# A change to a kernel

A Trainium2 kernel in Tile for eight cores. Each change is traced through the code before it is run; then its result is given, and at the end why.

## The inputs

From the reference program:

~~~python
D_MODEL = 1024
BATCH = 1
SEQ = 1024
DEPTH = 1
HEAD_DIM = 64
MIX_WIDTH = D_MODEL
A_WIDTH = MIX_WIDTH // 2
B_WIDTH = MIX_WIDTH - A_WIDTH
A_HEADS = A_WIDTH // HEAD_DIM
B_HEADS = B_WIDTH // (2 * HEAD_DIM)
DIL_PATTERNS = ((128, 1), (512, 4), (2048, 16))
BAND_BLOCK = 128
Q_BLOCK = 128
N_EXPERTS = 32
TOP_K = 4
D_FF = D_MODEL
SWIGLU_LIMIT = 7.0
SWIGLU_ALPHA = 1.702
MOE_BLOCK = 128
RMS_EPS = 1e-6
ATTN_SCALE = HEAD_DIM ** -0.5
IN_SIZES = (A_WIDTH, A_WIDTH, A_WIDTH, B_WIDTH, B_WIDTH, B_WIDTH)
IN_WIDTH = sum(IN_SIZES)
IN_SPLITS = tuple(int(v) for v in np.cumsum(IN_SIZES)[:-1])
kernel_name = 'hymba_style_dilated_diffattn_moe_block'
_drawn_inputs = setup_float32
def setup_float32(seed: int = 0) -> dict:
    key = jax.random.key(0)
    ks = jax.random.split(key, 24)
    def nrm(k, shape, scale):
        return jax.random.normal(k, shape, jnp.float32) * scale
    def gain(k, shape):
        return 1.0 + nrm(k, shape, 0.05)
    L = DEPTH
    return {
        'x': nrm(ks[0], (BATCH, SEQ, D_MODEL), 1.0),
        'c': nrm(ks[1], (BATCH, D_MODEL), 1.0),
        'w_ada': nrm(ks[2], (L, D_MODEL, 6 * D_MODEL), 0.5 * D_MODEL ** -0.5),
        'b_ada': nrm(ks[3], (L, 6 * D_MODEL), 0.02),
        'norm1_g': gain(ks[4], (L, D_MODEL)),
        'w_in': nrm(ks[5], (L, D_MODEL, IN_WIDTH), D_MODEL ** -0.5),
        'a_q_norm_g': gain(ks[6], (L, HEAD_DIM)),
        'a_k_norm_g': gain(ks[7], (L, HEAD_DIM)),
        'b_q_norm_g': gain(ks[8], (L, HEAD_DIM)),
        'b_k_norm_g': gain(ks[9], (L, HEAD_DIM)),
        'lambda_q1': nrm(ks[10], (L, HEAD_DIM), 0.1),
        'lambda_k1': nrm(ks[11], (L, HEAD_DIM), 0.1),
        'lambda_q2': nrm(ks[12], (L, HEAD_DIM), 0.1),
        'lambda_k2': nrm(ks[13], (L, HEAD_DIM), 0.1),
        'diff_norm_g': gain(ks[14], (L, 2 * HEAD_DIM)),
        'w_out': nrm(ks[15], (L, MIX_WIDTH, D_MODEL), MIX_WIDTH ** -0.5),
        'norm2_g': gain(ks[16], (L, D_MODEL)),
        'w_router': nrm(ks[17], (L, D_MODEL, N_EXPERTS), D_MODEL ** -0.5),
        'b_router': nrm(ks[18], (L, N_EXPERTS), 0.01),
        'w_gate_up': nrm(ks[19], (L, N_EXPERTS, D_MODEL, 2 * D_FF), D_MODEL ** -0.5),
        'b_gate_up': nrm(ks[20], (L, N_EXPERTS, 2 * D_FF), 0.01),
        'w_down': nrm(ks[21], (L, N_EXPERTS, D_FF, D_MODEL), D_FF ** -0.5),
        'b_down': nrm(ks[22], (L, N_EXPERTS, D_MODEL), 0.01),
    }
def setup_float32(seed=0):
    import zlib
    import numpy as np
    out = dict(_drawn_inputs(seed))
    spreads = {}
    factors = {'norm1_g': 3.248,
     'a_q_norm_g': 8.0,
     'a_k_norm_g': 8.0,
     'b_q_norm_g': 5.846,
     'b_k_norm_g': 5.38,
     'lambda_q1': 200.0,
     'lambda_q2': 72.592,
     'diff_norm_g': 4.256,
     'b_router': 15.411,
     'b_gate_up': 40.199,
     'b_down': 48.97,
     'norm2_g': 3.112,
     'lambda_k2': 8.0}
    for name, (base, spread) in spreads.items():
        noise = np.random.default_rng([zlib.crc32(name.encode()), seed]).standard_normal(out[name].shape)
        drawn = base * np.exp(spread * noise) if base else spread * noise
        out[name] = jnp.asarray(drawn.astype(out[name].dtype))
    for name, factor in factors.items():
        out[name] = (out[name] * factor).astype(out[name].dtype)
    return out
def setup_inputs():
    return {k: jnp.asarray(v).astype(jnp.bfloat16) for k, v in setup_float32(0).items()}
~~~

## The kernel

This version passes the check below. Parts that the changes do not touch are left out, as marked.

~~~python
import numpy as np
from concourse import mybir
import concourse.bass as bass
from concourse.kernels.custom_comms import mesh
G8 = [list(range(8))]
BF = mybir.dt.bfloat16
F16 = mybir.dt.float16
F32 = mybir.dt.float32
I32 = mybir.dt.int32
AF = mybir.ActivationFunctionType
OP = mybir.AluOpType
AX = mybir.AxisListType
ET = mybir.EngineType
NEG = -60000.0
CAP = 256
def input_shard_spec():
    ax = ("core_a", "core_b", "hbm")
    return {
        "w_ada": (None, None, ax),
        "b_ada": (None, ax),
        "w_gate_up": (None, ax, None, None),
        "b_gate_up": (None, ax, None),
        "w_down": (None, ax, None, None),
    }
def host_tables():
    i = np.arange(128)
    u = np.arange(1024)
    def lnc(d):
        c = (d >= 0) * ((d <= 128) * 1.0 + ((d % 4 == 0) & (d <= 512)) + (d % 16 == 0))
        return np.where(c > 0, np.log(np.maximum(c, 1)), NEG)
    def caus(d):
        return np.where(d >= 0, 0.0, NEG)
    t = {}
    t["tabA"] = lnc(i[:, None] - (u[None, :] - 896)).astype(np.float16)
    tb = []
    for par in range(2):
        tb.append(caus(par * 128 + i[:, None] - (u[None, :] - 768)))
    t["tabB"] = np.stack(tb).astype(np.float16)
    sl = []
    for r in range(8):
        sa = 2.0 ** -(r + 1)
        sb = 2.0 ** -(2 * (r // 2 + 1))
        sl.append(np.stack([sa * u, sb * u, sb * u])[None])
    t["slrow"] = np.stack(sl).astype(np.float16)
    t["identh"] = np.eye(128).astype(np.float16)
    tri = (i[:, None] < i[None, :]).astype(np.float16)
    t["tri"] = tri
    return t
def kernel(tc, ins, outs):
    nc = tc.nc
    out = outs[0]
    pid = nc.partition_id()
    par = pid % 2
    T = {k: nc.inline_tensor(v, name="ct_" + k) for k, v in host_tables().items()}
    import contextlib
    es = contextlib.ExitStack()
    with es:
        dp = es.enter_context(tc.tile_pool(name="dram", bufs=1, space=bass.MemoryType.DRAM))
        cp = es.enter_context(tc.sbuf_pool(name="const", bufs=1))
        wp = es.enter_context(tc.sbuf_pool(name="wts", bufs=1))
        pools = {}
        def after(a, b):
            tc.add_manual_dep(a.ins, b.ins.name, mybir.DependencyInfo(mybir.DependencyClass.NoSync, mybir.DependencyReason.SCHED_ONLY), reason="issue order")
        phase = contextlib.ExitStack()
        es.enter_context(phase)
        def set_psum(**kw):
            phase.close()
            pools.clear()
            for k, n in kw.items():
                pools[k] = phase.enter_context(tc.tile_pool(name="ps" + k, bufs=n, space=bass.MemoryType.PSUM, reuse_waits="tile"))
        def pA(shape, dt=F32):
            return pools["A"].tile(shape, dt, name="pa", tag="pa")
        def pB(shape, dt=F32):
            return pools["B"].tile(shape, dt, name="pb", tag="pb")
        def pP(shape, dt=F32):
            return pools["P"].tile(shape, dt, name="pp", tag="pp")
        def pS(shape, dt=F32):
            return pools["S"].tile(shape, dt, name="psm", tag="psm")
        def pX(shape, dt=F32):
            return pools["X"].tile(shape, dt, name="px", tag="px")
        set_psum(P=2, X=1, B=1, S=2, T=1, O=1)
        def pT1(shape, dt=F16):
            return pools["T"].tile(shape, dt, name="pt1", tag="pt1")
        def pO(shape, dt=F32):
            return pools["O"].tile(shape, dt, name="po", tag="po")
        mm = nc.tensor.matmul
        V, S, GP = nc.vector, nc.scalar, nc.gpsimd
        hall = dp.tile([1024, 1024], F16, name="hall")
        parts = [dp.tile([1280, 512], BF, name="part%d" % h) for h in range(2)]
        identh = cp.tile([128, 128], F16, name="identh")
        identb = cp.tile([128, 128], BF, name="identb")
        tri = cp.tile([128, 128], F16, name="tri")
        eps = cp.tile([128, 1], F32, name="eps")
        ones16 = cp.tile([128, 128], F16, name="ones16")
        vrow = cp.tile([128, 128], BF, name="vrow")
        vcol = cp.tile([128, 32], F32, name="vcol")
        vc2 = cp.tile([128, 80], F32, name="vc2")
        gateB = cp.tile([128, 2, 1024], F16, name="gateB")
        x2 = cp.tile([128, 1024], F32, name="x2")
        modc = cp.tile([128, 48], F32, name="modc")
        G2 = cp.tile([128, 8], F32, name="G2")
        V.memset(eps[:], 1e-6)
        V.memset(ones16[:], 1.0)
        vrow2 = cp.tile([128, 128], BF, name="vrow2")
        nc.sync.dma_start(out=identh[:], in_=T["identh"][:, :])
        nc.sync.dma_start(out=vrow[0:8, :], in_=ins["c"][0].rearrange("(a b) -> a b", b=128))
        for nm, r0, n in [("b_ada", 24, 6), ("norm1_g", 8, 8), ("norm2_g", 16, 8)]:
            nc.scalar.dma_start(out=vrow[r0:r0 + n, :], in_=ins[nm][0].rearrange("(a b) -> a b", b=128))
        V.memset(vrow2[:], 0.0)
        nc.gpsimd.dma_start(out=vrow2[0:1, :], in_=ins["diff_norm_g"][0:1, :])
        for k, nm in enumerate(["a_q_norm_g", "a_k_norm_g", "b_q_norm_g", "b_k_norm_g", "lambda_q1", "lambda_k1", "lambda_q2", "lambda_k2"]):
            nc.gpsimd.dma_start(out=vrow2[1 + k:2 + k, 0:64], in_=ins[nm][0:1, :])
        nc.gpsimd.dma_start(out=vrow2[16:80, :], in_=ins["b_gate_up"][0].rearrange("e (a b) -> (e a) b", b=128))
        ap = es.enter_context(contextlib.ExitStack())
        at = ap.enter_context(tc.sbuf_pool(name="att", bufs=1))
        at2 = ap.enter_context(tc.sbuf_pool(name="att2", bufs=2))
        e0 = ap.enter_context(tc.sbuf_pool(name="xw", bufs=1))
        e1s = ap.enter_context(contextlib.ExitStack())
        e1 = e1s.enter_context(tc.sbuf_pool(name="early", bufs=1))
        wada = e1.tile([128, 8, 768], BF, name="wada", tag="r2")
        wsrc = ins["w_ada"][0].rearrange("(k p) n -> p k n", p=128)
        for h in range(2):
            nc.sync.dma_start(out=wada[:, 4 * h:4 * h + 4, :], in_=wsrc[:, 4 * h:4 * h + 4, :])
        wq = []
        def wload(out, in_, lim=3):
            d = nc.sync.dma_start(out=out, in_=in_)
            if len(wq) >= lim:
                tc.add_manual_dep(d.ins, wq[-lim].ins.name, mybir.DependencyInfo(mybir.DependencyClass.Sync, mybir.DependencyReason.DATA), reason="few loads in flight")
            wq.append(d)
            return d
        xw = e0.tile([128, 8, 1024], BF, name="xw", tag="xw")
        xsb = xw
        xsrc = ins["x"][0].rearrange("(t p) d -> p t d", p=128)
        wload(xsb[:, 0:2, :], xsrc[:, 0:2, :])
        wraw = e1.tile([128, 8, 576], BF, name="wraw")
        wi = ins["w_in"][0].rearrange("(k p) n -> p k n", p=128)
        hB = pid // 2
        wload(wraw[:, :, 0:64], wi[:, :, bass.ds(pid * 64, 64)], 2)
        wload(wraw[:, :, 64:128], wi[:, :, bass.ds(pid * 64 + 512, 64)], 2)
        wload(wraw[:, :, 256:320], wi[:, :, bass.ds(pid * 64 + 1024, 64)], 2)
        wload(wraw[:, :, 128:256], wi[:, :, bass.ds(hB * 128 + 2048, 128)], 2)
        wload(wraw[:, :, 320:448], wi[:, :, bass.ds(hB * 128 + 2560, 128)], 2)
        wload(wraw[:, :, 448:576], wi[:, :, bass.ds(hB * 128 + 1536, 128)], 2)
        wload(xsb[:, 2:4, :], xsrc[:, 2:4, :], 2)
        kT = at.tile([128, 3, 1024], F16, name="kT")
        V.memset(kT[64:128, :, :], 0.0)
        wload(out=kT[64:65, :, :], in_=T["slrow"][bass.ds(pid, 1), 0, :, :])
        tabA = at.tile([128, 1024], F16, name="tabA")
        tabB = at.tile([128, 1024], F16, name="tabB")
        wload(out=tabA[:], in_=T["tabA"][:, :])
        wload(out=tabB[:], in_=T["tabB"][bass.ds(par, 1), :, :].rearrange("o p n -> p (o n)"))
        wload(out=tri[:], in_=T["tri"][:, :])
        gu_t, dn_t = {}, {}
        def load_gu(e, pool, tag, src=None):
            gu = pool.tile([128, 8, 2048], BF, name="gu", tag=tag)
            gs = ins["w_gate_up"][0, e if src is None else src].rearrange("(k p) n -> p k n", p=128)
            ld = wload if src is None else (lambda o, i, lim=3: nc.sync.dma_start(out=o, in_=i))
            for h in range(8):
                ld(gu[:, h, :], gs[:, h, :])
            gu_t[e] = gu
        def load_dn(e, pool, tag, lim=3, src=None):
            dn = pool.tile([128, 8, 1024], BF, name="dn", tag=tag)
            ds_ = ins["w_down"][0, e if src is None else src].rearrange("(k p) n -> p k n", p=128)
            ld = wload if src is None else (lambda o, i, lim=3: nc.sync.dma_start(out=o, in_=i))
            for h in range(4):
                ld(dn[:, 2 * h:2 * h + 2, :], ds_[:, 2 * h:2 * h + 2, :], lim)
            dn_t[e] = dn
        bdn = cp.tile([32, 1024], BF, name="bdn")
        wr = cp.tile([128, 8, 32], BF, name="wr")
        wload(out=wr[:], in_=ins["w_router"][0].rearrange("(k p) n -> p k n", p=128))
        brr = cp.tile([1, 32], BF, name="brr")
        wload(out=brr[:], in_=ins["b_router"][0:1, :])
        wload(out=bdn[:], in_=ins["b_down"][0])
        xmine = cp.tile([128, 1024], BF, name="xmine")
        wload(out=xmine[:], in_=ins["x"][0, bass.ds(pid * 128, 128), :])
        for h in range(2, 4):
            wload(xsb[:, 2 * h:2 * h + 2, :], xsrc[:, 2 * h:2 * h + 2, :])
        load_gu(0, wp, "gu0")
        dn_t[0] = wp.tile([128, 8, 1024], BF, name="dn", tag="dn0")
        gu_t[1] = wp.tile([128, 8, 2048], BF, name="gu", tag="gu1")
        pieces = []
        for h in range(4):
            pieces.append((dn_t[0][:, 2 * h:2 * h + 2, :], ins["w_down"][0, 0].rearrange("(k p) n -> p k n", p=128)[:, 2 * h:2 * h + 2, :]))
        for h in range(8):
            pieces.append((gu_t[1][:, h, :], ins["w_gate_up"][0, 1].rearrange("(k p) n -> p k n", p=128)[:, h, :]))
        wosrc = ins["w_out"][0].rearrange("(k p) n -> p k n", p=128)
        def loads(t):
            wload(xw[:, t, :], wosrc[:, t, :])
            for _ in range(1 + t % 2 if t < 7 else 3):
                if pieces:
                    wload(*pieces.pop(0))
        msch = contextlib.ExitStack()
        V.tensor_copy(identb[:], identh[:])
        qTa = at.tile([128, 1024], F16, name="qTa")
        qTb = at.tile([128, 2, 512], F16, name="qTb")
        vA = at.tile([128, 8, 64], F16, name="vA")
        vB = at.tile([128, 8, 128], F16, name="vB")
# ... lines 198 to 201 left out
        ones32 = at.tile([128, 128], F32, name="ones32")
# ... lines 203 to 206 left out
        sc = at.tile([128, 8], F32, name="sc")
# ... lines 208 to 210 left out
        V.tensor_tensor(out=sc[:], in0=sc[:], in1=vcol[:, 0:8], op=OP.mult)
        c2 = at.tile([128, 8, 2], F16, name="c2")
        V.tensor_copy(c2[:, :, 0], sc[:])
        V.tensor_tensor(out=c2[:, :, 1], in0=sc[:], in1=c2[:, :, 0], op=OP.subtract)
# ... lines 215 to 218 left out
        mloc = at.tile([128, 6], F32, name="mloc")
        V.tensor_reduce(out=mloc[:], in_=pm[:], axis=AX.X, op=OP.add)
        V.tensor_tensor(out=mloc[:], in0=mloc[:], in1=vcol[:, 24:30], op=OP.add)
        mesh.tile_mesh_allgather_device(tc, modc[:].rearrange("p (r f) -> p r f", r=8), mloc[:], "R p f -> S p R f", replica_groups=G8)
        mhalf = cp.tile([128, 8], F32, name="mhalf")
        V.memset(mhalf[:], -0.5)
        ssx = at.tile([128, 8], F32, name="ssx")
        rstd = at.tile([128, 8], F32, name="rstd")
        xT = e1.tile([128, 8, 1024], BF, name="xT")
        xpt = {}
        def xtile(t):
            pt = pX([128, 8, 128], BF)
            for k in range(8):
                nc.tensor.transpose(pt[:, k, :], xsb[:, t, k * 128:(k + 1) * 128], identb[:])
            jk = at2.tile([128, 1024], BF, name="jk", tag="jk", bufs=1)
            S.activation(jk[:], xsb[:, t, :], AF.Square, accum_out=ssx[:, t:t + 1])
            xpt[t] = pt
        def xtile2(t):
            V.tensor_copy(xT[:, :, t * 128:(t + 1) * 128], xpt[t][:])
            GP.tensor_scalar(rstd[:, t:t + 1], ssx[:, t:t + 1], 1.0 / 1024, 1e-6, op0=OP.mult, op1=OP.add)
            GP.tensor_tensor(out=rstd[:, t:t + 1], in0=rstd[:, t:t + 1], in1=mhalf[:, 0:1], op=OP.pow)
            loads(t)
# ... lines 241 to 243 left out
        G1 = at.tile([128, 8], F32, name="G1")
        V.scalar_tensor_tensor(out=G1[:], in0=modc[:, 8:16], scalar=1.0, in1=vcol[:, 8:16], op0=OP.add, op1=OP.mult)
        sh16 = at.tile([128, 16], F16, name="sh16")
        V.tensor_copy(sh16[:, 0:8], modc[:, 0:8])
        ws = e1.tile([128, 8, 576], F16, name="ws", tag="r2")
        for k in range(8):
            if k % 3 == 2:
                S.mul(ws[:, k, 0:448], wraw[:, k, 0:448], G1[:, k:k + 1])
            else:
                V.tensor_scalar_mul(ws[:, k, 0:448], wraw[:, k, 0:448], G1[:, k:k + 1])
        bB = e1.tile([128, 576], F32, name="bB")
        def setup1():
            pb1 = pS([128, 448])
            for k in range(8):
                mm(pb1[:], lhsT=sh16[:, k:k + 1].to_broadcast([128, 128]), rhs=wraw[:, k, 0:448], start=(k == 0), stop=(k == 7))
            S.copy(bB[:, 0:448], pb1[:])
            for k in range(8):
                GP.tensor_scalar(ws[:, k, 448:576], wraw[:, k, 448:576], G1[:, k:k + 1], None, op0=OP.mult)
            pb2 = pS([128, 128])
            for k in range(8):
                mm(pb2[:], lhsT=sh16[:, k:k + 1].to_broadcast([128, 128]), rhs=wraw[:, k, 448:576], start=(k == 0), stop=(k == 7))
            S.copy(bB[:, 448:576], pb2[:])
        gq = at.tile([128, 2], F32, name="gq")
        lp = at.tile([128, 2], F32, name="lp")
        le = at.tile([128, 2], F32, name="le")
        nlam = at.tile([128, 1], F32, name="nlam")
        bvA = at.tile([128, 64], F32, name="bvA")
        bvB = at.tile([128, 128], F32, name="bvB")
        mg = at.tile([128, 16], F16, name="mg")
        identf = cp.tile([128, 128], F32, name="identf")
        wrs = at.tile([128, 8, 32], F16, name="wrs")
        rB = at.tile([128, 32], F32, name="rB")
        dg = at.tile([128, 1], F32, name="dg")
# ... lines 277 to 317 left out
        mx = at.tile([128, 16], F32, name="mx")
        lsum = at.tile([128, 16], F32, name="lsum")
        sendA = at.tile([128, 8, 64], F16, name="sendA")
        recvA = at.tile([128, 8, 64], F16, name="recvA")
        sendB = at.tile([128, 8, 128], F16, name="sendB")
        recvB = at.tile([128, 8, 128], F16, name="recvB")
        rstdq = at.tile([128, 4], F32, name="rstdq")
        def proj(t):
# ... lines 326 to 335 left out
            tq = at2.tile([128, 256], F32, name="tq", tag="tq")
# ... lines 337 to 339 left out
            sq = at2.tile([128, 256], F32, name="sq", tag="sq")
            S.activation(sq[:], tq[:], AF.Square)
            yield
            s4 = at2.tile([128, 4], F32, name="s4", tag="s4")
# ... lines 344 to 350 left out
            qn = at2.tile([128, 256], F16, name="qn", tag="qn")
# ... lines 352 to 361 left out
        def projq(s):
# ... lines 363 to 369 left out
            tq = at2.tile([128, 128], F32, name="tqq", tag="tqq")
            V.scalar_tensor_tensor(out=tq[:], in0=pp[:], scalar=rstdq[:, s:s + 1], in1=bB[:, 448:576], op0=OP.mult, op1=OP.add)
            sq = at2.tile([128, 128], F32, name="sqq", tag="sqq")
            S.activation(sq[:], tq[:], AF.Square)
            yield
            s4 = at2.tile([128, 2], F32, name="s4q", tag="s4q")
# ... lines 376 to 380 left out
            qn = at2.tile([128, 128], F16, name="qnq", tag="qnq")
# ... lines 382 to 393 left out
        def attend(kind, idx, c=0):
            if kind == "A":
                q = qTa[:, idx * 128:(idx + 1) * 128]
                ki, nb, tab, col, vt, vw = 0, idx + 1, tabA[:, 896 - 128 * idx:1024], idx, vA, 64
            else:
                q = qTb[:, c, idx * 128:(idx + 1) * 128]
                ki, nb, tab, col, vt, vw = 1 + c, 2 * idx + 2, tabB[:, 768 - 256 * idx:1024], 8 + 2 * idx + c, vB, 128
            n = nb * 128
            mx0 = at2.tile([128, 1], F32, name="mx0", tag="mx0")
# ... lines 403 to 409 left out
            sm = at2.tile([128, 1024], F32, name="sm", tag="sm")
            for c0 in range(0, n, 512):
                w = min(512, n - c0)
                V.tensor_tensor_reduce(out=sm[:, c0:c0 + w], in0=p1[c0][:, :w], in1=tab[:, c0:c0 + w], scale=-1.0,
                                       scalar=1e30 if c0 == 0 else mx0[:], op0=OP.add, op1=OP.min, accum_out=mx[:, col:col + 1] if n - c0 <= 512 else mx0[:])
            yield
            P = at2.tile([128, 1024], F16, name="P", tag="P")
# ... lines 417 to 422 left out
            PT = at2.tile([128, 8, 128], F16, name="PT", tag="PT")
            uc[0] += 1
            (S.copy if uc[0] % 2 and nb > 2 else V.tensor_copy)(PT[:, :nb, :], pt[:, :nb, :])
            yield
            po = pO([128, 128])
# ... lines 428 to 430 left out
            rc = at2.tile([128, 1], F32, name="rc", tag="rc")
# ... lines 432 to 435 left out
            if c == 0:
                o0 = at2.tile([128, 128], F32, name="o0", tag="o0")
# ... lines 438 to 442 left out
            od = at2.tile([128, 128], F32, name="od", tag="od")
            V.scalar_tensor_tensor(out=od[:], in0=po[:, 0:128], scalar=rc[:], in1=o0[:], op0=OP.mult, op1=OP.add)
            ss = at2.tile([128, 1], F32, name="ss", tag="ss")
            V.scalar_tensor_tensor(out=o0[:], in0=od[:], scalar=1.0 / 128, in1=od[:], op0=OP.mult, op1=OP.mult, accum_out=ss[:])
            rs = at2.tile([128, 1], F32, name="rs", tag="rs")
# ... lines 448 to 452 left out
        oT = at.tile([128, 8, 128], F16, name="oT")
        pmx = []
        def outA():
# ... lines 456 to 460 left out
            for h in range(2):
                hs = slice(h * 512, (h + 1) * 512)
                pmx.append(pP([128, 512]))
                mm(pmx[h][:], lhsT=identb[:], rhs=xmine[:, hs], start=True, stop=False)
            for k in range(4):
                yield
                for h in range(2):
                    mm(pmx[h][:], lhsT=oT[:, k, :], rhs=xw[:, k, h * 512:(h + 1) * 512].bitcast(F16), start=False, stop=False)
        def wscale(k):
            GP.tensor_tensor(out=xw[:, k, :].bitcast(F16), in0=xw[:, k, :], in1=gateB[:, 0, :], op=OP.mult)
        s1, s2 = [], []
        for t in range(8):
            s1.append((("P", t), proj(t)))
            if t == 0:
                s1.append((("setup2",), setup2()))
            if t % 2:
                s1.append((("Q", t // 2), projq(t // 2)))
        for t in range(4):
            s2.append((("A", t), attend("A", t), [("P", t), ("setup2",)]))
            if t % 2:
                for c in range(2):
                    s2.append((("B", t // 2, c), attend("B", t // 2, c), [("P", t), ("Q", t // 2)]))
        for t in range(4, 8):
            s2.append((("A", t), attend("A", t), [("P", t)]))
        for t in range(2, 4):
            for c in range(2):
                s2.append((("B", t, c), attend("B", t, c), [("P", 2 * t + 1), ("Q", t)]))
        done, active, step, last, nsc, sentA = set(), [], 0, -9, 0, False
        while s1 or s2 or active:
            if s1 and step % 3 == 0:
                active.append(s1.pop(0))
                while s1 and s1[0][0][0] != "P":
                    active.append(s1.pop(0))
            if s2 and all(d in done for d in s2[0][2]) and step - last >= (3 if s1 else 2):
                active.append(s2.pop(0))
                last = step
            for g in list(active):
# ... lines 498 to 513 left out
        oh23 = rw.tile([128, 16, 128], F16, name="oh23")
        hv = rw.tile([128, 32, 3, 2], F16, name="hv")
        lof = rw.tile([128, 32], F32, name="lof")
        iotaf = rw.tile([128, 128], F16, name="iotaf")
        dummy = rw.tile([128, 2], F32, name="dummy")
        xg0 = [rw.tile([128, 1024], F16, name="xg0%d" % c) for c in range(2)]
        mesh.tile_mesh_alltoall_device(tc, recvB[:], sendB[:], "R p S f -> S p R f", replica_groups=G8)
        rt = e2
        GP.iota(iotaf[:], [[1, 128]], base=-1024, channel_multiplier=0, allow_small_or_imprecise_dtypes=True)
        thr = rw.tile([1, 6], F32, name="thr")
        GP.iota(thr[:], [[128, 6]], base=CAP, channel_multiplier=0, allow_small_or_imprecise_dtypes=True)
        tk1 = rt.tile([128, 8], F32, name="tk1")
        GP.iota(tk1[:], [[128, 8]], base=1, channel_multiplier=1, allow_small_or_imprecise_dtypes=True)
        GP.iota(dummy[:], [[128, 2]], base=1025, channel_multiplier=1, allow_small_or_imprecise_dtypes=True)
        rb4 = e2.tile([128, 4, 128], F16, name="rb4")
        V.tensor_copy(rb4[:].unsqueeze(2), recvB[:].rearrange("p (h two) d -> p h two d", two=2)[:, :, bass.ds(par, 1), :])
# ... lines 530 to 533 left out
        xh = e2.tile([128, 1024], F16, name="xh")
        s2 = e2.tile([128, 2], F32, name="s2")
        hT = e2.tile([128, 8, 128], F16, name="hT")
        jk = at2.tile([128, 1024], BF, name="jk", tag="jk", bufs=1)
        for h in range(2):
            hs = slice(h * 512, (h + 1) * 512)
            for k in range(4, 8):
                mm(pmx[h][:], lhsT=oT[:, k, :], rhs=xw[:, k, hs].bitcast(F16), start=False, stop=(k == 7))
        HS = [slice(0, 512), slice(512, 1024)]
        gt = cp.tile([128, 33], F32, name="gt")
        rs2 = gt[:, 32:33]
        gall = cp.tile([128, 8, 33], F32, name="gall")
        with tc.collective(replica_groups=G8, shared_outs=[gall[:], hall[:]], sems=2) as cc:
            sg_, sh_ = cc.sems
            pth = []
            for h in range(2):
                V.tensor_copy(xh[:, HS[h]], pmx[h][:])
                if h == 0:
                    ih = cc.remote_dma_broadcast_einops(hall[:, HS[0]], xh[:, HS[0]], remote_sem=sh_, repeat="R p f -> S (R p) f")
                S.activation(jk[:, HS[h]], xh[:, HS[h]], AF.Square, scale=1.0 / 32, accum_out=s2[:, h:h + 1])
                pth.append((pX if h == 0 else pT1)([128, 8, 128], F16))
                for k in range(4):
                    kk = h * 4 + k
# ... lines 557 to 564 left out
            lg = at.tile([128, 32], F32, name="lg")
            V.scalar_tensor_tensor(out=lg[:], in0=plg[:], scalar=rs2, in1=rB[:], op0=OP.mult, op1=OP.add)
            t8 = at.tile([128, 8], F32, name="t8")
            V.max(t8[:], lg[:])
            nm = at.tile([128, 1], F32, name="nm")
            V.tensor_scalar_mul(nm[:], t8[:, 0:1], -1.0)
            ex = at.tile([128, 32], F32, name="ex")
            S.activation(ex[:], lg[:], AF.Exp, bias=nm[:])
            gs = at.tile([128, 1], F32, name="gs")
            V.scalar_tensor_tensor(out=gt[:, 0:32], in0=lg[:], scalar=t8[:, 3:4], in1=ex[:], op0=OP.is_ge, op1=OP.mult, accum_out=gs[:])
            V.reciprocal(gs[:], gs[:])
            V.tensor_scalar_mul(gt[:, 0:32], gt[:, 0:32], gs[:])
            ig = cc.remote_dma_broadcast_einops(gall[:], gt[:], remote_sem=sg_, repeat="R p f -> S p R f")
            ih += cc.remote_dma_broadcast_einops(hall[:, HS[1]], xh[:, HS[1]], remote_sem=sh_, repeat="R p f -> S (R p) f")
            cc.wait_inc(sg_, ig, acquire=[gall[:]])
            cc.wait_inc(sh_, ih, acquire=[hall[:]])
        Mk = rt.tile([128, 8, 4], F16, name="Mk")
        mine = gall[:, :, bass.ds(pid * 4, 4)]
        V.tensor_scalar(Mk[:], mine, 0.0, None, op0=OP.is_gt)
        pos = pT1([128, 8, 4], F32)
# ... lines 585 to 589 left out
        Gm = rt.tile([128, 8, 4], F32, name="Gm")
        V.tensor_copy(Gm[:], mine)
        pf = rt.tile([128, 32], F32, name="pf")
        V.scalar_tensor_tensor(out=pf[:], in0=Mk[:].rearrange("p a b -> p (a b)"), scalar=-1024.0, in1=pos[:].rearrange("p a b -> p (a b)"), op0=OP.mult, op1=OP.add)
        oh01 = rt.tile([128, 16, 128], F16, name="oh01")
        av = rt.tile([128, 32, 2], F32, name="av")
        fl = "p a b -> p (a b)"
        V.tensor_scalar(av[:, :, 1], pf[:], -896.0, None, op0=OP.is_ge)
        V.scalar_tensor_tensor(out=lof[:], in0=av[:, :, 1], scalar=-128.0, in1=pf[:], op0=OP.mult, op1=OP.add)
        def onehots(e):
            for r in range(8):
                o = (oh01 if e < 2 else oh23)[:, r * 2 + e % 2, :]
                d = (V if e < 2 else GP).tensor_scalar(o, iotaf[:], lof[:, r * 4 + e:r * 4 + e + 1], None, op0=OP.is_equal)
                if e >= 2:
                    after(d, gath[1, 1][1])
# ... lines 605 to 607 left out
        GP.tensor_tensor(out=hv[:, :, 0, :].rearrange("p (a b) c -> p a b c", b=4), in0=av4, in1=tk1[:].unsqueeze(2).unsqueeze(3).to_broadcast([128, 8, 4, 2]), op=OP.mult)
        V.tensor_tensor(out=hv[:, :, 1, :], in0=av[:], in1=Gm[:].rearrange(fl).unsqueeze(2).to_broadcast([128, 32, 2]), op=OP.mult)
        V.tensor_tensor(out=hv[:, :, 2, :].rearrange("p (a b) c -> p a b c", b=4), in0=av4,
                        in1=gall[:, :, 32:33].unsqueeze(3).to_broadcast([128, 8, 4, 2]), op=OP.mult)
        iga = cp.tile([128, 4, 2], I32, name="iga")
        isc = cp.tile([128, 4, 2], I32, name="isc")
        inv = cp.tile([128, 4, 2], F32, name="inv")
        gslot = cp.tile([128, 4, 2], F32, name="gslot")
        rslot = cp.tile([128, 4, 2], F32, name="rslot")
        lastmm = [None]
        def table(e, pt):
            for r in range(8):
                d = mm(pt.rearrange(fl), lhsT=(oh01 if e < 2 else oh23)[:, r * 2 + e % 2, :], rhs=hv[:, r * 4 + e, :, :].rearrange(fl), start=(r == 0), stop=(r == 7))
                if e >= 2:
                    after(d, lastmm[0])
            V.tensor_scalar(iga[:, e, :], pt[:, 0, :], -1.0, 0.0, op0=OP.add, op1=OP.max)
            V.tensor_copy(rslot[:, e, :], pt[:, 2, :])
            V.tensor_copy(gslot[:, e, :], pt[:, 1, :])
            V.scalar_tensor_tensor(out=inv[:, e, :], in0=pt[:, 0, :], scalar=0.5, in1=dummy[:], op0=OP.is_lt, op1=OP.mult)
            V.tensor_tensor(out=inv[:, e, :], in0=inv[:, e, :], in1=pt[:, 0, :], op=OP.add)
            V.tensor_scalar_add(isc[:, e, :], inv[:, e, :], -1.0)
        gath = {}
        for e in range(2):
            if e:
                onehots(e)
            ptb = (pX if e == 0 else pT1)([128, 3, 2], F32)
            table(e, ptb[:])
            for c in range(2):
                if e == 0:
                    d = GP.indirect_dma_start(out=xg0[c][:], out_offset=None, in_=hall[:], in_offset=bass.IndirectOffsetOnAxis(ap=iga[:, 0, c:c + 1], axis=0))
                    gath[0, c] = (xg0[c], d)
        cnf = cp.tile([128, 4], F32, name="cnf")
        V.tensor_reduce(out=cnf[:], in_=pcn[:].rearrange("p (a b) -> p b a", b=4), axis=AX.X, op=OP.add)
        cni = cp.tile([1, 4], I32, name="cni")
        V.tensor_scalar(cni[:], cnf[0:1, :], 256.0, 1.0, op0=OP.min, op1=OP.max)
        ext = rt.tile([1, 4, 6], F32, name="ext")
        xch = cp.tile([1, 8], I32, name="xch")
        xcf = rt.tile([1, 8], F32, name="xcf")
        V.tensor_tensor(out=ext[:], in0=cnf[0:1, :].unsqueeze(2).to_broadcast([1, 4, 6]), in1=thr[:].unsqueeze(1).to_broadcast([1, 4, 6]), op=OP.is_gt)
        V.tensor_reduce(out=xcf[:, 0:4], in_=ext[:], axis=AX.X, op=OP.add)
        V.tensor_reduce(out=xcf[:, 4:5], in_=xcf[:, 0:4], axis=AX.X, op=OP.add)
        V.tensor_copy(xch[:, 0:5], xcf[:, 0:5])
        for h in range(2):
            S.copy(x2[:, HS[h]], pmx[h][:])
        S.activation(nm[:], eps[:], AF.Silu)
        msch.close()
# ... lines 654 to 657 left out
        def pG(shape, dt=F32):
            return pools["G"].tile(shape, dt, name="pg", tag="pg")
        def pT(shape, dt=F16):
            return pools["T"].tile(shape, dt, name="ptt", tag="ptt")
        def pY(shape, dt=F32):
            return pools["Y"].tile(shape, dt, name="py", tag="py")
        def gather(e):
            for c in range(2):
                xg = mp.tile([128, 1024], F16, name="xg", tag="xg", bufs=2)
                d = GP.indirect_dma_start(out=xg[:], out_offset=None, in_=hall[:], in_offset=bass.IndirectOffsetOnAxis(ap=iga[:, e, c:c + 1], axis=0))
                gath[e, c] = (xg, d)
        gather(1)
        wq.append(gath[1, 1][1])
        wq.append(gath[1, 1][1])
        wq.append(gath[1, 1][1])
        bu1 = mp.tile([128, 64], F32, name="bu1", bufs=1)
        V.tensor_scalar_add(bu1[:], vc2[:, 16:80], 1.0)
        g2s = mp.tile([128, 8], F32, name="g2s", bufs=1)
        V.tensor_scalar_mul(g2s[:], modc[:, 40:48], 1.0 / 1.702)
        uts = [mp.tile([128, 256], F16, name="ut%d" % i, bufs=1) for i in range(3)]
        sgs = [mp.tile([128, 256], F16, name="sg%d" % i, bufs=1) for i in range(3)]
        yTs = [mp.tile([128, 8, 256], F16, name="yT%d" % i, bufs=1) for i in range(2)]
        for tl in yTs[1:] + uts + sgs + yTs[:1]:
            V.memset(tl[:], 0.0) if tl is yTs[1] else GP.memset(tl[:], 0.0)
        zsrc = yTs[1][:].rearrange("p a b -> p (a b)").bitcast(BF)
        for p_ in parts:
# ... lines 684 to 686 left out
        def scatter(h, idx, src):
            return GP.indirect_dma_start(out=parts[h][:], out_offset=bass.IndirectOffsetOnAxis(ap=idx, axis=0), in_=src, in_offset=None, compute_op=OP.add)
        def overflow():
            lo = mp.tile([128, 32], F32, name="lo", bufs=1)
            Mo = mp.tile([128, 8, 4], F16, name="Mo", bufs=1)
            hs3 = mp.tile([128, 32, 3], F16, name="hs3", bufs=1)
            xq = mp.tile([128, 3], F32, name="xq", bufs=1)
            xi = mp.tile([128, 2], I32, name="xi", bufs=1)
            V.tensor_scalar(Mo[:], gall[:, :, bass.ds(pid * 4, 4)], 0.0, None, op0=OP.is_gt)
            V.tensor_tensor(out=hs3[:], in0=hv[:, :, :, 0], in1=hv[:, :, :, 1], op=OP.add)
            po_ = pY([128, 256])
# ... lines 698 to 703 left out
            for e in range(4):
                nx = nc.values_load(xch[0:1, e:e + 1], min_val=0, max_val=6)
                with tc.If(nx > 0):
# ... lines 707 to 709 left out
                    lc = mp.tile([128, 8], F32, name="lc", bufs=1)
                    V.tensor_copy(lc[:], lo[:].rearrange("p (a b) -> p a b", b=4)[:, :, e])
                    with tc.For_i(0, nx, 1):
                        ob = oh23
                        for r in range(8):
                            V.tensor_scalar(ob[:, r, :], iotaf[:], lc[:, r:r + 1], None, op0=OP.is_equal)
                        pt = pY([128, 256])
                        for r in range(8):
                            mm(pt[:, 0:3], lhsT=ob[:, r, :], rhs=hs3[:, r * 4 + e, :], start=(r == 0), stop=(r == 7))
                        V.tensor_copy(xq[:], pt[:, 0:3])
                        V.tensor_scalar(xi[:, 0:1], xq[:, 0:1], -1.0, 0.0, op0=OP.add, op1=OP.max)
                        xg = mp.tile([128, 1024], F16, name="xgo", tag="yb", bufs=3)
                        GP.indirect_dma_start(out=xg[:], out_offset=None, in_=hall[:], in_offset=bass.IndirectOffsetOnAxis(ap=xi[:, 0:1], axis=0))
                        inv1 = mp.tile([128, 1], F32, name="inv1", bufs=1)
                        V.scalar_tensor_tensor(out=inv1[:], in0=xq[:, 0:1], scalar=0.5, in1=dummy[:, 0:1], op0=OP.is_lt, op1=OP.mult)
                        V.tensor_tensor(out=inv1[:], in0=inv1[:], in1=xq[:, 0:1], op=OP.add)
                        V.tensor_scalar_add(xi[:, 1:2], inv1[:], -1.0)
                        V.tensor_scalar_add(lc[:], lc[:], -128.0)
                        V.tensor_scalar_mul(xg[:], xg[:], xq[:, 2:3])
                        px = pT([128, 8, 128])
                        for k in range(8):
                            nc.tensor.transpose(px[:, k, :], xg[:, k * 128:(k + 1) * 128], identh[:])
                        XT = mp.tile([128, 8, 256], BF, name="XT", tag="XT")
                        for k in range(8):
                            V.tensor_scalar(XT[:, k, 0:128], px[:, k, :], G2[:, k:k + 1], modc[:, 24 + k:25 + k], op0=OP.mult, op1=OP.add)
                        act = mp.tile([128, 8, 256], BF, name="act", tag="act", bufs=1)
                        for m in range(8):
                            pgu = pG([128, 2, 256])
                            for h in range(2):
                                for k in range(8):
                                    mm(pgu[:, h, 0:128], lhsT=gu[:, k, h * 1024 + m * 128:h * 1024 + (m + 1) * 128], rhs=XT[:, k, 0:128], start=(k == 0), stop=(k == 7))
                            g = mp.tile([128, 256], F32, name="g", tag="g")
                            V.tensor_scalar(g[:, 0:128], pgu[:, 0, 0:128], vc2[:, 16 + e * 16 + m:17 + e * 16 + m], 7.0, op0=OP.add, op1=OP.min)
                            sg, u = sgs[m % 3], uts[m % 3]
                            S.activation(sg[:, 0:128], g[:, 0:128], AF.Silu, scale=1.702)
                            V.tensor_scalar(u[:, 0:128], pgu[:, 1, 0:128], bu1[:, 8 + e * 16 + m:9 + e * 16 + m], 8.0, op0=OP.add, op1=OP.min)
                            V.scalar_tensor_tensor(out=act[:, m, 0:128], in0=u[:, 0:128], scalar=-6.0, in1=sg[:, 0:128], op0=OP.max, op1=OP.mult)
                        yT = yTs[1]
                        for m in range(8):
                            py = pY([128, 256])
                            for k in range(8):
                                mm(py[:, 0:128], lhsT=dn[:, k, m * 128:(m + 1) * 128], rhs=act[:, k, 0:128], start=(k == 0), stop=(k == 7))
                            S.activation(yT[:, m, 0:128], py[:, 0:128], AF.Identity, scale=g2s[:, m:m + 1])
                        pt2 = pT([128, 8, 128])
                        for k in range(8):
                            nc.tensor.transpose(pt2[:, k, :], yT[:, k, 0:128], identh[:])
                        yb = mp.tile([128, 1024], BF, name="yb", tag="yb", bufs=3)
                        S.mul(yb[:], pt2[:].rearrange("p a b -> p (a b)"), xq[:, 1:2])
                        for h in range(2):
                            scatter(h, xi[:, 1:2], yb[:, HS[h]])
        ov = nc.values_load(xch[0:1, 4:5], min_val=0, max_val=24)
        with tc.If(ov > 0, preferred_fallthrough_block=False):
            overflow()
        load_gu(2, mw, "gu2")
        load_dn(2, mw, "dn2")
        XTs = {}
        def xtr(e, c):
            if c == 0:
                XTs[e] = mp.tile([128, 8, 256], BF, name="XT", tag="XT")
            XT = XTs[e]
            xg = gath[e, c][0]
            V.tensor_scalar_mul(xg[:], xg[:], rslot[:, e, c:c + 1])
            px = pT([128, 8, 128])
            for k in range(8):
                nc.tensor.transpose(px[:, k, :], xg[:, k * 128:(k + 1) * 128], identh[:])
            for k in range(8):
                o = XT[:, k, c * 128:(c + 1) * 128]
                if e == 0 and c == 0:
                    S.activation(o, px[:, k, :], AF.Identity, scale=G2[:, k:k + 1], bias=modc[:, 24 + k:25 + k])
                else:
                    V.tensor_scalar(o, px[:, k, :], G2[:, k:k + 1], modc[:, 24 + k:25 + k], op0=OP.mult, op1=OP.add)
        def yout(e, c, hh=(0, 1)):
            yT = yTs[e % 2]
            n = len(hh)
            pt = pT([128, 8, 128])
            for k in range(4 * n):
                nc.tensor.transpose(pt[:, k, :], yT[:, 4 * hh[0] + k, c * 128:(c + 1) * 128], identh[:])
            yb = mp.tile([128, 1024], BF, name="yb", tag="yb", bufs=3)
            src = pt[:, 0:4 * n, :].rearrange("p a b -> p (a b)")
            if c == 0 and e == 3:
                V.tensor_scalar_mul(yb[:, 0:512 * n], src, gslot[:, e, c:c + 1])
            else:
                S.mul(yb[:, 0:512 * n], src, gslot[:, e, c:c + 1])
            for i, h in enumerate(hh):
                d = scatter(h, isc[:, e, c:c + 1], yb[:, 512 * i:512 * (i + 1)])
                if c == 1:
                    tc.declare_no_dep(d.ins, scat[h].ins, reason="the chunks of one expert are disjoint rows")
                scat[h] = d
        gtT = mp.tile([32, 128], F16, name="gtT", bufs=1)
        base = x2
        def bpart(h):
            if h == 0:
                pgt = pY([128, 256])
                nc.tensor.transpose(pgt[0:32, 0:128], gt[:, 0:32], identf[:])
                S.copy(gtT[:], pgt[0:32, 0:128])
            cs = slice(h * 256, (h + 1) * 256)
            bt = mp.tile([128, 256], F32, name="bt", tag="bt", bufs=2)
            pbd = pY([128, 256])
            mm(pbd[:], lhsT=gtT[:], rhs=bdn[:, cs], start=True, stop=True)
            S.copy(bt[:], pbd[:])
            GP.tensor_tensor(out=bt[:], in0=bt[:], in1=gateB[:, 1, cs], op=OP.mult)
            GP.tensor_tensor(out=base[:, cs], in0=base[:, cs], in1=bt[:], op=OP.add)
        xtr(0, 0)
        xtr(0, 1)
        onehots(2)
        onehots(3)
        SR = {}
        for nm, eng in (("pe", nc.tensor), ("dve", V), ("act", S)):
            vals = [eng.value_load(cni[0:1, e:e + 1], min_val=1, max_val=256) for e in range(4)]
            regs = [eng.shape_register(e) for e in range(4)]
            eng.move_shape(regs, [[(1, v)] for v in vals])
            SR[nm] = regs
        for e in range(4):
            gu, dn = gu_t[e], dn_t[e]
            XT = XTs[e]
            act = mp.tile([128, 8, 256], BF, name="act", tag="act", bufs=1)
            rp, rv, ra = SR["pe"][e], SR["dve"][e], SR["act"][e]
            for m in range(8):
                pgu = pG([128, 2, 256])
                for h in range(2):
                    for k in range(8):
                        lastmm[0] = mm(pgu[:, h, :].shape_from_register(rp), lhsT=gu[:, k, h * 1024 + m * 128:h * 1024 + (m + 1) * 128], rhs=XT[:, k, :].shape_from_register(rp), start=(k == 0), stop=(k == 7))
                bg = vc2[:, 16 + e * 16 + m:17 + e * 16 + m]
                bu = bu1[:, 8 + e * 16 + m:9 + e * 16 + m]
                g = mp.tile([128, 256], F32, name="g", tag="g")
                V.tensor_scalar(g[:].shape_from_register(rv), pgu[:, 0, :].shape_from_register(rv), bg, 7.0, op0=OP.add, op1=OP.min)
                sg, u = sgs[m % 3], uts[m % 3]
                S.activation(sg[:].shape_from_register(ra), g[:].shape_from_register(ra), AF.Silu, scale=1.702)
                V.tensor_scalar(u[:].shape_from_register(rv), pgu[:, 1, :].shape_from_register(rv), bu, 8.0, op0=OP.add, op1=OP.min)
                V.scalar_tensor_tensor(out=act[:, m, :], in0=u[:], scalar=-6.0, in1=sg[:], op0=OP.max, op1=OP.mult)
                if e == 1 and m in (4, 5, 6, 7):
                    bpart(m - 4)
                if e == 0 and m in (6, 7):
                    ptb = pY([128, 256])
                    table(m - 4, ptb[:, 0:6].rearrange("p (a b) -> p a b", b=2))
                if m == 1 and e > 0:
                    yout(e - 1, 0)
                if m == 2 and e > 0:
                    yout(e - 1, 1)
            if e == 0:
                load_gu(3, wp, "gu0")
            if e < 3:
                xtr(e + 1, 0)
                xtr(e + 1, 1)
            if e < 2:
                gather(e + 2)
            yT = yTs[e % 2]
            if e == 3:
                break
            for m in range(8):
                py = pY([128, 256])
                for k in range(8):
                    mm(py[:].shape_from_register(rp), lhsT=dn[:, k, m * 128:(m + 1) * 128], rhs=act[:, k, :].shape_from_register(rp), start=(k == 0), stop=(k == 7))
                S.activation(yT[:, m, :].shape_from_register(ra), py[:].shape_from_register(ra), AF.Identity, scale=g2s[:, m:m + 1])
            if e == 0:
                load_dn(3, wp, "dn0")
        rf = mw.tile([128, 2, 8, 1024], BF, name="rf", tag="gu2")
        recv, fall = rf[:, 0], rf[:, 1]
        fin = xg0[0][:].bitcast(BF)
        osrc = out[0].rearrange("(r p) f -> p r f", p=128)
        def down(m):
            py = pY([128, 256])
            for k in range(8):
                mm(py[:].shape_from_register(rp), lhsT=dn[:, k, m * 128:(m + 1) * 128], rhs=act[:, k, :].shape_from_register(rp), start=(k == 0), stop=(k == 7))
            S.activation(yT[:, m, :].shape_from_register(ra), py[:].shape_from_register(ra), AF.Identity, scale=g2s[:, m:m + 1])
        with tc.collective(replica_groups=G8, shared_outs=[recv, fall], sems=4) as cc:
            sems = list(cc.sems)
            def a2a(h):
                return cc.remote_dma_broadcast_einops(recv[:, :, HS[h]], parts[h][0:1024, :], remote_sem=sems[h], rearrange="R (S p) n -> S p R n")
            for m in range(5):
                down(m)
            yout(3, 0, (0,))
            yout(3, 1, (0,))
            inc = [a2a(0)]
            for m in range(5, 8):
                down(m)
            yout(3, 0, (1,))
            yout(3, 1, (1,))
            inc.append(a2a(1))
            ag = []
            for h in range(2):
                hs = HS[h]
                cc.wait_inc(sems[h], inc[h], acquire=[recv[:, :, hs]])
                ps = pG([128, 512])
                for r in range(8):
                    mm(ps[:], lhsT=identb[:], rhs=recv[:, r, hs], start=(r == 0), stop=(r == 7))
                V.tensor_tensor(out=fin[:, hs], in0=ps[:], in1=base[:, hs], op=OP.add)
                ag.append(cc.remote_dma_broadcast_einops(fall[:, :, hs], fin[:, hs], remote_sem=sems[2 + h], repeat="R p f -> S p R f"))
            for h in range(2):
                cc.wait_inc(sems[2 + h], ag[h], acquire=[fall[:, :, HS[h]]])
        for hs in HS:
            nc.sync.dma_start(out=osrc[:, :, hs], in_=fall[:, :, hs])
~~~

## The check

Each version is built for the chip and then run in the instruction-level simulator with its race detector on. The run must end, and the outputs must be finite and agree with the reference within bounds. A version can fail by a data race, a semaphore race, a deadlock, NaN or inf, wrong values, a read of memory that it has not written, or a refusal by the build. The simulator fills memory that was never written with NaN and refuses most reads of bytes that still belong to an earlier tile. Tile gives a tile its slot at its first write; tiles of one tag take their slots in the order in which the code first writes them, while other ready work may be reordered; a deadlock over slots is found when the kernel is built. The race detector takes semaphore waits and drains, with what follows from them, as order. Queue order serves between TensorE's matmuls and transposes, except in the row-tile case below; on another engine it does not order a compute instruction's write after an earlier compute instruction's read, whatever the distance. It also counts as data races, when nothing orders them, two engines on one PSUM bank and 32-partition quadrant, reads included; two matmuls from different row tiles of one tiling mode into one bank and quadrant; and two Pool instructions in which different Q7 cores both read or both write the same 16 partitions, the cores being counted from each operand's start partition. A wait on an engine's compute instruction covers its earlier compute instructions. Most reads of SBUF or PSUM bytes last written under another tensor's name are refused, padding included.

## Change 1, to the kernel above

~~~diff
--- before.py
+++ after.py
@@ -2,6 +2,7 @@
 from concourse import mybir
 import concourse.bass as bass
 from concourse.kernels.custom_comms import mesh
+from concourse.libnrt import CoreAddress, get_dma_mask_from_physical, logical_to_physical_core_id
 G8 = [list(range(8))]
 BF = mybir.dt.bfloat16
 F16 = mybir.dt.float16
@@ -865,7 +866,6 @@
                 load_dn(3, wp, "dn0")
         rf = mw.tile([128, 2, 8, 1024], BF, name="rf", tag="gu2")
         recv, fall = rf[:, 0], rf[:, 1]
-        fin = xg0[0][:].bitcast(BF)
         osrc = out[0].rearrange("(r p) f -> p r f", p=128)
         def down(m):
             py = pY([128, 256])
@@ -886,16 +886,22 @@
             yout(3, 0, (1,))
             yout(3, 1, (1,))
             inc.append(a2a(1))
-            ag = []
             for h in range(2):
                 hs = HS[h]
                 cc.wait_inc(sems[h], inc[h], acquire=[recv[:, :, hs]])
                 ps = pG([128, 512])
                 for r in range(8):
                     mm(ps[:], lhsT=identb[:], rhs=recv[:, r, hs], start=(r == 0), stop=(r == 7))
-                V.tensor_tensor(out=fin[:, hs], in0=ps[:], in1=base[:, hs], op=OP.add)
-                ag.append(cc.remote_dma_broadcast_einops(fall[:, :, hs], fin[:, hs], remote_sem=sems[2 + h], repeat="R p f -> S p R f"))
-            for h in range(2):
-                cc.wait_inc(sems[2 + h], ag[h], acquire=[fall[:, :, HS[h]]])
-        for hs in HS:
-            nc.sync.dma_start(out=osrc[:, :, hs], in_=fall[:, :, hs])
+                V.tensor_tensor(out=fall[:, 0, hs], in0=ps[:], in1=base[:, hs], op=OP.add)
+                for arm in tc.SwitchCoreId([ET.Pool]):
+                    rank = arm.logical % 8
+                    first = arm.logical - rank
+                    p0 = logical_to_physical_core_id(first, arm.node_id_4)
+                    if rank:
+                        to = CoreAddress.from_physical(p0)
+                        cc.remote_dma(fall[:, rank, hs], fall[:, 0, hs], remote_sem=sems[2 + h], pid=to.pnc, routing_id=to.rid,
+                                      dma_engine_mask=get_dma_mask_from_physical(arm.pa.phys, p0))
+                    else:
+                        n = sum(bin(get_dma_mask_from_physical(logical_to_physical_core_id(first + r, arm.node_id_4), p0)).count("1") for r in range(1, 8))
+                        cc.wait_inc(sems[2 + h], n, acquire=[fall[:, 1:8, hs]])
+                nc.sync.dma_start(out=osrc[:, :, hs], in_=fall[:, :, hs])
~~~

### Trace

1. The diff, hunk by hunk.
 - Imports: `CoreAddress`, `get_dma_mask_from_physical` and `logical_to_physical_core_id` are added. No memory is touched.
 - `fin = xg0[0][:].bitcast(BF)` is removed, so the staging buffer for the final rows goes away.
 - In the loop over `h`, the vector add now writes `fall[:, 0, hs]`.
 - The broadcast of `fin` into `fall` on every core is replaced by a `tc.SwitchCoreId([ET.Pool])`. Ranks 1 to 7 send `fall[:, 0, hs]` to `fall[:, rank, hs]` on the group's first core, with `sems[2 + h]`. Rank 0 waits for `n` on that semaphore.
 - The loop of two waits after it is removed.
 - The output DMA moves into the `h` loop, inside the collective, after the switch.

2. Shapes and bytes of the shared tile. `rf = mw.tile([128, 2, 8, 1024], BF, name="rf", tag="gu2")` takes 2*8*1024*2 = 32768 bytes per partition. The earlier tile of that tag is the `gu` of `load_gu(2, mw, "gu2")`, of 8*2048*2 = 32768 bytes. So `rf` covers exactly the bytes of expert 2's gate/up weights. `recv` is the first 16 KiB (gu rows k = 0 to 3) and `fall` the second 16 KiB (k = 4 to 7). Growth is zero, so no space sum is needed.

3. Is the new vector write legal and ordered? `V.tensor_tensor(out=fall[:, 0, hs], in0=ps[:], in1=base[:, hs], op=OP.add)` has one PSUM input, `ps` of [128, 512] fp32 (2 KiB, one bank), and one SBUF input, `base`. The Trainium skill's PSUM page allows at most one tensor input from PSUM for VectorE, and that holds. The output is bf16 in SBUF, so the 4-byte write rule for PSUM does not apply. For h = 0 it writes columns 0 to 511 of row 0, for h = 1 columns 512 to 1023, so the two trips are disjoint. The old reader of these bytes, expert 2's matmuls, precedes the tile's first use through the slot release. This closes.

4. Can a peer write land in rank 0's `fall` too early? A sender on rank r writes `fall[:, r, hs]` on rank 0, r = 1 to 7, while rank 0's own add writes row 0. The targets are pairwise disjoint. `fall` is in `shared_outs=[recv, fall]`, and a sender reaches this point only after `cc.wait_inc(sems[h], inc[h], ...)`, which needs the `a2a(h)` data from every core, rank 0 included. Rank 0 sends that data inside the collective, after it has finished with expert 2. Its expert 2 gate/up matmuls come before expert 3's output, the last that is scattered into `parts`. This closes.

5. Does rank 0's count match its increments? `n` is a sum over r = 1 to 7 of the set bits in `get_dma_mask_from_physical(physical(first + r), p0)`. Each sender passes `get_dma_mask_from_physical(arm.pa.phys, p0)`, the same function with the sender's own physical id. The Trainium skill states that each participating DMA engine posts its own increment; for a masked remote transfer it does not give the count. The popcount per sender fits one increment per engine in the mask. With h = 0 the semaphore is `sems[2]`, with h = 1 `sems[3]`, so the two trips cannot fill each other's count. On ranks 1 to 7 nothing increments or waits on these semaphores. No stuck wait or mixed count is visible.

6. Is the send ordered after the add? The remote DMA reads `fall[:, 0, hs]` on Pool, which the vector engine has just written under the same tile; Tile tracks that read after write. The following `sync` DMA only reads row 0, so it does not conflict with the send. On h = 1 the add writes other columns than the first trip's send reads. This closes.

7. What waits went with the removed block? Formerly every core executed `cc.wait_inc(sems[2 + h], ag[h], acquire=[fall[:, :, HS[h]]])`, after a broadcast with `repeat="R p f -> S p R f"` had filled all eight rows on all eight cores. Now the only acquire is `fall[:, 1:8, hs]` in the `else` arm, taken by rank 0. On rank 0, row 0 is written locally and rows 1 to 7 by the seven senders, so its read of all rows is covered.

8. Does the output DMA run only on rank 0? `nc.sync.dma_start(out=osrc[:, :, hs], in_=fall[:, :, hs])` stands at the indentation of `for arm in ...`, beside the switch and not within an arm. The switch names only `ET.Pool`; the DMA is on `nc.sync`. So all eight cores execute it for h = 0 and h = 1.

9. Who wrote `fall[:, 1:8, hs]` on rank 3? The vector add wrote row 0. Its remote DMA writes `fall[:, 3, hs]`, but with `pid=to.pnc, routing_id=to.rid`, where `to` is core `first`; that write is in rank 0's SBUF, and rank 3's row 3 stays as it was. No other core sends to rank 3, since every sender's `to` is `p0`. The a2a filled only `recv`. So for h = 0, rows 1 to 7, columns 0 to 511 (7*1024 = 7168 bytes per partition) on rank 3 hold what `load_gu(2, mw, "gu2")` put there: w_gate_up rows under the name `gu`.

10. Does anything make that read acceptable? The tile is named `rf`, and the bytes were last written under `gu`. The check refuses most reads of bytes last written under another tensor's name. Listing `fall` in `shared_outs` declares the tile for peers but moves no bytes to rank 3, and the only acquire of rows 1 to 7 is in rank 0's arm. The same happens on ranks 1 to 7, in both trips. Without the refusal, those cores' `out` would hold weights in rows 128 to 1023, finite but wrong; and whether their `out` is compared cannot be seen. Row 0 there would also carry the core's own rows rather than rank 0's.

11. Weighing. The certain fault, on every schedule, is that ranks 1 to 7 read rows 1 to 7 of `fall`, which still belong to expert 2's `gu`. It is met at the first output DMA, before any comparison of values, so a stale read comes ahead of wrong values. The semaphore count is the next place to doubt, and it looks consistent. What remains for a pass is that the seven unused cores' reads escape the stale-byte test and that only rank 0's output counts. The forecast is a refused read of another tile's data. The omitted lines do not bear on this.

Verdict before the run: it reads memory that it has not written, or goes out of bounds (chance of passing: 14 in 100).

### Result

The version read memory that it had not written, or went out of bounds.

~~~text
concourse.bass_interp.WorkerFailure: Worker process crashed during simulation: 2 (exit code 1), 3 (exit code 1), 4 (exit code 1), 5 (exit code 1), 6 (exit code 1), 7 (exit code 1), 8 (exit code 1)
Worker 2 raised RuntimeError: Attempt to read data for sbuf tensor rf_4517 (id: 388) accessed memory that's potentially conflicting with
- gu_3084 (line 156, id: 329)
(The other workers' errors are in this exception's `raised`, and on stderr.)
~~~

## Trying a fix

Steps 8 to 10 found it. Workers 2 to 8, likely ranks 1 to 7, read `rf_4517` rows last written as `gu_3084`. Only rank 0's arm acquires `fall[:, 1:8, hs]`, so the output DMA belongs there, on Pool, the switch's only engine.

~~~diff
--- before.py
+++ after.py
@@ -905,3 +905,3 @@
                         n = sum(bin(get_dma_mask_from_physical(logical_to_physical_core_id(first + r, arm.node_id_4), p0)).count("1") for r in range(1, 8))
                         cc.wait_inc(sems[2 + h], n, acquire=[fall[:, 1:8, hs]])
-                nc.sync.dma_start(out=osrc[:, :, hs], in_=fall[:, :, hs])
+                        GP.dma_start(out=osrc[:, :, hs], in_=fall[:, :, hs])
~~~

Ranks 1 to 7 then read only row 0, which their own add wrote. Rank 0's DMA waits inside its arm for the seven senders' count and for its own add. Nothing grows in memory. The main risk is that the check compares `out` on the other cores, where it stays unwritten; a wrong popcount or a refusal of a plain DMA inside an arm weighs less. A pass is more likely than not. Chance of passing: 72 in 100.

The patched version passed the check.

The run confirms that the seven cores' all-row read was the fault; the patched version was not run on a chip. Only worker 2's printed error names `rf_4517` and `gu_3084`. The patch cures it: ranks 1 to 7 no longer issue that read. It gives up the `nc.sync` queue, so rank 0's Pool waits for the first half's rows. Keeping `nc.sync` in that arm, with its engine added to the switch, is untested.

## Why change 1 failed

The check's rule decides the case: most reads of bytes last written under another tensor's name are refused, this DMA's among them, and listing `fall` in `shared_outs` writes nothing.

In the earlier kernel the `repeat="R p f -> S p R f"` broadcast filled all eight rows on every core, under `acquire=[fall[:, :, HS[h]]]`.

On a chip (not run) stale weights would go only into outputs of ranks 1 to 7 that are evidently not compared, so only the checker objects.

The trace in hindsight. The forecast was right. Steps 8 and 9 decided it.
Steps 1 and 7: "Rank 0 waits for `n`" and "every core executed" take `cc.wait_inc` for an instruction. By default it executes nothing; the core's later reads and writes of the acquired rows wait for the count.
Step 4: "reaches this point only after `cc.wait_inc(sems[h], inc[h], ...)`" is false for the same reason: that call holds no engine. The send waits through the add, `ps` and the matmuls reading acquired `recv`.
Step 5: "On ranks 1 to 7 nothing increments or waits on these semaphores" is false: the join pads the other arms to the largest count, and in the failing version the later DMA waits for it.
Step 6: "The following `sync` DMA only reads row 0" is false if it means that row 0 is all the DMA reads: `fall[:, :, hs]` is eight rows. The conclusion stands, since neither it nor the send writes row 0.
The passing run bears out, in the simulator, step 5's count, and it settles step 10's doubt about comparison: the patched version leaves `out` unwritten on ranks 1 to 7 and passes. Step 10's second fault, row 0 with the core's own rows there, is gone too, since those cores store nothing.

To carry over. When an all-core broadcast becomes a gather to one core, check every later read that still runs on all cores: on the others, each byte it covers needs a write into that core's tile under the tile's own name, by the core itself or by a peer's send that the read waits for, or the read belongs in the gathering core's arm.
